# A change to a kernel

A Trainium2 kernel in raw Bass. Each change is traced through the code before it is run; then its result is given, and at the end why.

## The inputs

From the reference program:

~~~python
D_MODEL = 1024
BATCH = 1
SEQ = 1024
DEPTH = 1
D_MIX = D_MODEL
A_GROUPS = 8
A_GROUP_DIM = 64
A_WIDTH = A_GROUPS * A_GROUP_DIM
A_CONV = 3
DN_HEADS = 4
DN_HEAD_DIM = 128
DN_WIDTH = DN_HEADS * DN_HEAD_DIM
DN_CONV = 4
CHUNK = 64
D_FF = 2816
FF_CONV = 3
P_IN = 3 * A_WIDTH + 4 * DN_WIDTH + 2 * DN_HEADS
N_MOD = 6
EPS = 1e-6
kernel_name = "hybrid_shortconv_gdn_convffn_adaln"
_drawn_inputs = setup_inputs
def setup_inputs(seed: int = 0) -> dict:
    key = jax.random.key(seed)
    ks = jax.random.split(key, 20)
    f32 = jnp.float32
    def nrm(k, shape, s):
        return jax.random.normal(k, shape, f32) * s
    def gain(k, shape):
        return 1.0 + 0.02 * jax.random.normal(k, shape, f32)
    dt = jnp.exp(jax.random.uniform(ks[10], (DEPTH, DN_HEADS), f32, math.log(1e-3), math.log(1e-1)))
    return {
        'x': nrm(ks[0], (BATCH, SEQ, D_MODEL), 1.0),
        'c': nrm(ks[1], (BATCH, D_MODEL), 1.0),
        'ada_w': nrm(ks[2], (DEPTH, D_MODEL, N_MOD * D_MODEL), 0.5 * D_MODEL ** -0.5),
        'ada_b': nrm(ks[3], (DEPTH, N_MOD * D_MODEL), 0.02),
        'norm1_w': gain(ks[4], (DEPTH, D_MODEL)),
        'w_in': nrm(ks[5], (DEPTH, D_MODEL, P_IN), D_MODEL ** -0.5),
        'conv_a_w': nrm(ks[6], (DEPTH, A_CONV, A_WIDTH), A_CONV ** -0.5),
        'norm_a_w': gain(ks[7], (DEPTH, A_WIDTH)),
        'conv_qkv_w': nrm(ks[8], (DEPTH, DN_CONV, 3 * DN_WIDTH), DN_CONV ** -0.5),
        'a_log': jnp.log(jax.random.uniform(ks[9], (DEPTH, DN_HEADS), f32, 1.0, 16.0)),
        'dt_bias': dt + jnp.log(-jnp.expm1(-dt)),
        'norm_dn_w': gain(ks[11], (DEPTH, DN_HEAD_DIM)),
        'w_out': nrm(ks[12], (DEPTH, D_MIX, D_MODEL), D_MIX ** -0.5),
        'norm2_w': gain(ks[13], (DEPTH, D_MODEL)),
        'w_up': nrm(ks[14], (DEPTH, D_MODEL, 2 * D_FF), D_MODEL ** -0.5),
        'conv_ff_w': nrm(ks[15], (DEPTH, FF_CONV, 2 * D_FF), FF_CONV ** -0.5),
        'w_down': nrm(ks[16], (DEPTH, D_FF, D_MODEL), D_FF ** -0.5),
        'norm_f_w': gain(ks[17], (D_MODEL,)),
    }
def setup_inputs(seed=0):
    import zlib
    import numpy as np
    out = dict(_drawn_inputs(seed))
    spreads = {}
    factors = {'norm1_w': 6.676,
     'norm_a_w': 8.0,
     'a_log': 3.026,
     'norm_dn_w': 8.0,
     'norm2_w': 8.0,
     'norm_f_w': 2.887}
    for name, (base, spread) in spreads.items():
        noise = np.random.default_rng([zlib.crc32(name.encode()), seed]).standard_normal(out[name].shape)
        drawn = base * np.exp(spread * noise) if base else spread * noise
        out[name] = __import__('jax').numpy.asarray(drawn.astype(out[name].dtype))
    for name, factor in factors.items():
        out[name] = (out[name] * factor).astype(out[name].dtype)
    return out
~~~

## The kernel

This version passes the check below. Parts that the changes do not touch are left out, as marked.

~~~python
import math
from contextlib import ExitStack
import concourse.bass as bass
from concourse import mybir
F32 = mybir.dt.float32
F32R = mybir.dt.float32r
ALU = mybir.AluOpType
ACT = mybir.ActivationFunctionType
AX_X = mybir.AxisListType.X
P = 128
KIB = 1024
BANK = 512
def ds(start, n):
    return bass.ds(start, n)
def build_program(nc, x, c, ada_w, ada_b, norm1_w, w_in, conv_a_w, norm_a_w, conv_qkv_w, a_log,
# ... lines 16 to 20 left out
    NH = a_log.shape[1]
    KT = D // P
    TT = L // P
# ... lines 24 to 27 left out
    GROUP = 64
    LEVELS = 7
    SUB = 16
    NB = P // SUB
    assert (L, D, AT, NH, DNW) == (1024, 1024, 4, 4, NH * P) and FT % 2 == 0
    ctx = ExitStack()
    with ctx:
        base = 16512 + 64
# ... lines 36 to 49 left out
        def small(name, shape, dt=F32):
            n = 4 * math.prod(shape)
            t = sb(name, cursor[0], shape, dt)
            cursor[0] += (n + 31) // 32 * 32
            assert cursor[0] <= 229344, cursor
            return t
        ident = small("ident", [P])
        ones = small("ones", [P])
        causal = small("causal", [P])
# ... lines 59 to 61 left out
        B_LEVELS = list(range(int(math.log2(SUB)), LEVELS))
        LB = len(B_LEVELS)
# ... lines 64 to 81 left out
        ba = small("ba", [TT, 2 * NH])
        w_ba = small("w_ba", [KT, 2 * NH])
        gate_rows = small("gate_rows", [2, NH])
        g = small("g", [TT, NH])
        beta = small("beta", [TT, NH])
        neg_beta = small("neg_beta", [TT, NH])
        tmp_g = sb("tmp_g", o_w + 52 * KIB + 4 * LEVELS * P, [TT, NH])
        tmp_m = sb("tmp_m", o_w + 52 * KIB + 4 * LEVELS * P + 128, [TT, NH])
        gate_by_head = sb("gate_by_head", cursor[0] - 4 * (TT * NH * 3 + 2 * NH + KT * 2 * NH + TT * 2 * NH),
# ... lines 91 to 97 stand in the diff
        rows_b = sb("rows_b", o_w + 24 * KIB + 512, [P])
        rows_c = sb("rows_c", o_w + 24 * KIB + 1024, [P])
# ... lines 100 to 114 left out
        ada_sum = small("ada_sum", [6, P])
        p1 = sb("p1", o_sum, [BANK])
        def dn(name, n, slots=None):
            shape = [NH, P] if slots is None else [slots, NH, P]
            return sb(name, o_w + 2 * n * KIB, shape)
# ... lines 120 to 126 stand in the diff
        um = dn("um", 9, 2)
        um_done = dn("um_done", 11)
        kg = dn("kg", 12, 2)
        qd = dn("qd", 14, 2)
        att = dn("att", 16, 2)
        kd = dn("kd", 18, 2)
        rr = dn("rr", 20)
        vn = dn("vn", 21)
        st = dn("st", 22)
# ... lines 136 to 139 left out
        lower_lanes = sb("lower_lanes", o_w + 30 * KIB, [2, SUB, SUB])
# ... lines 141 to 185 left out
        grid_dram = nc.dram_tensor("grid_dram", [2, NH * TT, P], F32).ap()
# ... lines 187 to 189 left out
        def bank(n, count=1, width=None):
            v = ps[:, n:n + count, :].rearrange("p b n -> p (b n)")
            return v if width is None else v.rearrange("p (q n) -> p q n", n=width)
        def sem(name):
            return ctx.enter_context(nc.semaphore(name))
        def sems(name, count):
            return [sem(f"{name}{n}") for n in range(count)]
        class s:
# ... lines 198 to 212 left out
            tile_mm = sem("tile_mm")
            wo_raw_in = sem("wo_raw_in")
            dn_kc = sem("dn_kc")
# ... lines 216 to 251 left out
            dn_egb = sem("dn_egb")
            dn_kg = sem("dn_kg")
            dn_o = sem("dn_o")
            dn_qd = sem("dn_qd")
# ... lines 256 to 279 left out
            k_norm = sem("k_norm")
# ... lines 281 to 283 left out
            q_norm = sem("q_norm")
            z_taken = sems("z_taken", 2)
# ... lines 286 to 292 stand in the diff
            dn_kdec = sem("dn_kdec")
            dn_o_copied = sem("dn_o_copied")
            dn_t1 = sem("dn_t1")
            dn_t1_copied = sem("dn_t1_copied")
# ... lines 297 to 302 left out
            diag_moved = sem("diag_moved")
            lane_step = sem("lane_step")
# ... lines 305 to 323 left out
            gate_step = sem("gate_step")
# ... lines 325 to 365 left out
        AX, AC, AB, K, Q, V, Z = range(7)
# ... lines 367 to 382 left out
        def nth(pos, j):
            return j * NPOS + pos + 1
        def slot_free(pos, j):
            before = [p for p in range(pos) if W_SLOT[p] == W_SLOT[pos]]
            if before:
# ... lines 388 to 394 stand in the diff
        L_DONE = L_LOWER + 2 * (SUB - 1)
        (M_GRID, M_GATES) = (16, 32)
# ... lines 397 to 401 left out
        def wait_reuse(engine, sem, value):
            if not (isinstance(value, int) and value <= 0):
                engine.wait_ge(sem, value)
# ... lines 405 to 468 left out
        SUM_STEPS = 6
# ... lines 470 to 475 left out
        def _(sp):
# ... lines 477 to 501 left out
            sp.dma_start(gate_rows[:, 0, :], a_log.to_broadcast([P, NH])).then_inc(s.gate_rows_in, 16)
            sp.dma_start(gate_rows[:, 1, :], dt_bias.to_broadcast([P, NH])).then_inc(s.gate_rows_in, 16)
# ... lines 504 to 507 left out
            def load_w(pos, j):
# ... lines 509 to 512 left out
                else:
                    wait(s.w_lo_done, slot_free(pos, j))
                sp.dma_start(w_raw[:, slot, :, :],
                             columns).then_inc(raw_in(slot), 16)
            def load_ada(b, j):
                first = GT1 * P + (j * 8 + b) * P
                if b < 2:
                    wait(s.ada_mm, j)
                else:
                    wait(s.ada_summed, j * 8 + b - 1)
# ... lines 523 to 531 stand in the diff
                    load_w(AX, j + 1)
            load_w(AX, 0)
            sp.wait_ge(s.norm_lo, LO2)
            sp.wait_ge(s.norm_lo_odd, UNITS // 2)
            sp.wait_ge(s.ba_mm, UNITS)
# ... lines 537 to 547 stand in the diff
                sp.dma_start(kk_dram[hd, :, 0:P * P].rearrange("n (r c) -> r n c", c=P),
                             kk_rows[hd][:, :, :]).then_inc(s.diag_moved, 16)
            sp.wait_ge(s.diag_moved, M_KK_OUT)
            sp.wait_ge(s.w_lo_done, NH * NPOS)
            for m in range(2):
                blocks = kk_dram[2 * m:2 * m + 2, :, :].rearrange("h n (b e) -> (h n b) e", e=SUB * P + SUB)
                sp.dma_start(kk_lanes[:, m, :, :],
                             blocks[:, 0:SUB * P].rearrange("l (r c) -> l r c", c=P)[:, :, 0:SUB]
                             ).then_inc(s.diag_moved, 16)
            sp.wait_ge(s.lane_step, L_DONE)
            sp.dma_start(inv_dram.rearrange("(m h) n b r c -> (h n b) m (r c)", m=2),
                         inv_lanes[:, :, :, :].rearrange("p m r c -> p m (r c)")).then_inc(s.diag_moved, 16)
# ... lines 560 to 565 stand in the diff
                sp.dma_start(inv_rows[:, hd, 1:TT, :], inv_v[:, hd, 1:TT, :]).then_inc(s.diag_moved, 16)
            sp.wait_ge(s.mod_taken, NH)
            for n, column in enumerate((GT1, GT2)):
                sp.dma_start(gate_dram[n].rearrange("(k p) -> p k", p=P), mod[:, column:column + KT],
                             allow_slow_non_contiguous=True).then_inc(s.rows_moved, 16)
            sp.wait_ge(s.tile_mm, NH * NPOS)
            for k in range(KT):
                sp.dma_start(wo_raw_of(k), wout_v[:, k, :].rearrange("p (a n) -> p a n", n=BANK)
                             ).then_inc(s.wo_raw_in, 16)
            sp.wait_ge(s.ada_mm, NH)
# ... lines 576 to 581 stand in the diff
            sp.wait_ge(s.out_mm, 2 * TT)
            def load_up(f):
                raw, arrived = w_up_raw[f % 2], s.up_raw_in[f % 2]
# ... lines 585 to 639 left out
        def _(pool):
# ... lines 641 to 646 left out
            built(pool.affine_select(out=ident[:, :], in_=ident[:, :], compare_op=ALU.not_equal, fill=1.0,
                                     base=0, pattern=[[-1, P]], channel_multiplier=1))
# ... lines 649 to 652 left out
            built(pool.affine_select(out=causal[:, :], in_=ones[:, :], compare_op=ALU.is_ge, fill=0.0,
                                     base=0, pattern=[[1, P]], channel_multiplier=-1))
            gv = group_ones[:, :].rearrange("p (a n) -> p a n", n=GROUP)
            ov = ones[:, :].rearrange("p (a n) -> p a n", n=GROUP)
            built(pool.affine_select(out=gv, in_=ov, compare_op=ALU.is_ge, fill=0.0,
                                     base=0, pattern=[[-GROUP, P // GROUP], [0, GROUP]], channel_multiplier=1))
            built(pool.affine_select(out=gv, in_=gv, compare_op=ALU.is_ge, fill=0.0,
                                     base=GROUP - 1, pattern=[[GROUP, P // GROUP], [0, GROUP]],
                                     channel_multiplier=-1))
# ... lines 662 to 676 left out
            for n, width in enumerate((4, 2, 1)):
                pool.wait_ge(s.ada_first_step, n + 1)
                pool.tensor_tensor(a[:, 0:width, :], a[:, 0:width, :], a[:, width:2 * width, :],
                                   ALU.add).then_inc(s.ada_first_step, 1)
# ... lines 681 to 683 left out
            def ada_block(b, j):
                a, done = ada_raw[:, b % 2, :, :], (j * 8 + b) * 3
                pool.wait_ge(s.ada_in[b % 2], 16 * (4 * j + b // 2 + 1))
                pool.tensor_tensor(a, a, c_act[:, :].unsqueeze(2).to_broadcast([P, KT, P]),
                                   ALU.mult).then_inc(s.ada_step, 1)
                pool.wait_ge(s.ada_step, done + 1)
                pool.tensor_tensor(a[:, 0:4, :], a[:, 0:4, :], a[:, 4:8, :], ALU.add).then_inc(s.ada_step, 1)
                pool.wait_ge(s.ada_step, done + 2)
                pool.tensor_tensor(a[:, 0:2, :], a[:, 0:2, :], a[:, 2:4, :], ALU.add).then_inc(s.ada_step, 1)
                pool.wait_ge(s.ada_step, done + 3)
# ... lines 694 to 702 stand in the diff
                    proj_lo(AX, j + 1)
# ... lines 704 to 716 stand in the diff
                pool.tensor_tensor(qd[:, slot, :, :], q_t[:, :, ds(n * P, P)], egb[:, :, :],
                                   ALU.mult).then_inc(s.dn_qd, 1)
            def ya_lo(k):
                pool.wait_ge(s.ya_hi, k + 1)
                pool.tensor_tensor(h[:, :, 1, ds(k, 1), :].rearrange("p t a n -> p (a t) n"),
                                   a_t[:, ds(k, 1), :].rearrange("p a (t n) -> p (a t) n", n=P),
                                   h[:, :, 0, ds(k, 1), :].bitcast(F32).rearrange("p t a n -> p (a t) n"),
                                   ALU.subtract).then_inc(s.ya_lo, 1)
# ... lines 725 to 727 left out
            def yb_lo(hd):
                pool.wait_ge(s.yb_hi, hd + 1)
                pool.tensor_tensor(h[:, :, 1, AT + hd, :], q_t[:, hd, :].rearrange("p (t n) -> p t n", n=P),
                                   h[:, :, 0, AT + hd, :].bitcast(F32), ALU.subtract).then_inc(s.yb_lo, 1)
# ... lines 732 to 734 left out
            for index, lev in enumerate(B_LEVELS):
# ... lines 736 to 739 left out
                built(pool.affine_select(out=m, in_=m, compare_op=ALU.is_ge, fill=0.0, base=-b,
                                         pattern=[[-2 * b, nb], [0, b]], channel_multiplier=1))
                built(pool.affine_select(out=m, in_=m, compare_op=ALU.is_ge, fill=0.0, base=2 * b - 1,
                                         pattern=[[2 * b, nb], [0, b]], channel_multiplier=-1))
            m = level_mask[:, LB, :].rearrange("p (b n) -> p b n", n=SUB)
            built(pool.memset(m, 1.0))
            built(pool.affine_select(out=m, in_=m, compare_op=ALU.is_ge, fill=0.0, base=0,
                                     pattern=[[-SUB, NB], [0, SUB]], channel_multiplier=1))
            built(pool.affine_select(out=m, in_=m, compare_op=ALU.is_ge, fill=0.0, base=SUB - 1,
                                     pattern=[[SUB, NB], [0, SUB]], channel_multiplier=-1))
# ... lines 750 to 844 left out
        def _(act):
# ... lines 846 to 871 left out
            for u in range(UNITS):
                wait(s.norm_hf, u + 1)
                act.activation(unit(h, 0, u), hf_unit(u), ACT.Copy).then_inc(s.norm_hi, 1)
            wait(s.gates_in, 1)
            act.activation(tmp_g[:, :, :], tmp_g[:, :, :], ACT.Exp).then_inc(s.gate_act, 1)
            act.activation(beta[:, :, :], ba[:, :, 0:NH], ACT.Exp, scale=-1.0).then_inc(s.gate_act, 1)
            wait(s.gate_rows_in, 32)
            act.activation(gate_rows[:, 0, :], gate_rows[:, 0, :], ACT.Exp).then_inc(s.gate_act, 1)
            wait(s.gate_act, 1)
            act.activation(tmp_g[:, :, :], tmp_g[:, :, :], ACT.Ln, bias=one_col[:, 0:1]).then_inc(s.gate_act, 1)
            def tap(dst, src, weights, col, done):
                act.activation(dst, src, ACT.Copy, scale=weights[:, ds(col, 1)]).then_inc(done, 1)
            def inverse_norm(n, scale, bias):
# ... lines 885 to 887 left out
                if bias is None:
                    act.activation(sq[:, :], sq[:, :], ACT.Exp, scale=-0.5).then_inc(s.stat_rs, 1)
                else:
# ... lines 891 to 896 stand in the diff
                proj_hi(AC, j, j * NPOS)
                wait(s.tile_mm, j * NPOS + 1)
                act.activation(flat(a_t, j), bank(T_BANK[AX], 2), ACT.Copy).then_inc(s.ax_taken, 1)
# ... lines 900 to 902 left out
                proj_hi(K, j)
# ... lines 904 to 907 left out
                wait(s.tile_mm, j * NPOS + 4)
# ... lines 909 to 916 left out
                wait(s.tile_mm, j * NPOS + 5)
                tap(flat(q_t, j), bank(T_BANK[Q], 2), col_b, C_QKV + 3 * 3 * NH + j, s.conv_tapped)
                proj_hi(Z, j)
                wait(s.conv_step, 11 * j + 8)
                act.activation(flat(q_t, j), flat(q_t, j), ACT.Silu).then_inc(s.silu_done, 1)
                wait(s.tile_mm, j * NPOS + 6)
                tap(flat(v_t, j), bank(T_BANK[V], 2), col_b, C_QKV + 3 * 3 * NH + 2 * NH + j, s.conv_tapped)
                inverse_norm(3 * j + 1, 1.0, None)
# ... lines 925 to 930 stand in the diff
                                       bank(KK_BANK[index], 2), ACT.Copy).then_inc(s.kk_copied, 1)
# ... lines 932 to 940 stand in the diff
                for half in range(2):
                    act.activation(flat(z_t, j)[:, half * BANK:(half + 1) * BANK], bank(T_BANK[Z] + half),
# ... lines 943 to 947 left out
            def dn_vc(n):
                wait_reuse(act, s.dn_r, n)
# ... lines 950 to 975 stand in the diff
                if c:
                    act.wait_ge(s.dn_o, n - 1)
                    act.activation(q_t[:, :, ds((n - 2) * P, P)], bank(7, 1, P), ACT.Copy).then_inc(s.dn_o_copied, 1)
                if b:
                    act.wait_ge(s.dn_b, (n - 1) * B_STEPS + 3 * (LB - 1))
                    wait_reuse(act, s.dn_v, n - 1)
                    act.activation(um_done[:, :, 0:P // 2], um[:, 1 - slot, :, 0:P // 2],
                                   ACT.Copy).then_inc(s.dn_um_copied, 1)
            def ya_hi(k):
                act.activation(h[:, :, 0, ds(k, 1), :].rearrange("p t a n -> p (a t) n"),
                               a_t[:, ds(k, 1), :].rearrange("p a (t n) -> p (a t) n", n=P),
                               ACT.Copy).then_inc(s.ya_hi, 1)
            def wo_hi(k):
                wait(s.wo_gated, k + 1)
                act.activation(wo_part(k)[:, 0, :].rearrange("p (a n) -> p a n", n=BANK), wo_raw_of(k),
                               ACT.Copy).then_inc(s.wo_hi, 1)
            wait(s.tile_mm, NH * NPOS)
# ... lines 993 to 1210 left out
        def _(dve):
# ... lines 1212 to 1301 left out
            def conv_tap(dst, src, weight, lag, done):
                dve.scalar_tensor_tensor(out=dst[:, lag:L], in0=src[:, 0:L - lag], scalar=weight,
                                         in1=dst[:, lag:L], op0=ALU.mult, op1=ALU.add).then_inc(done, 1)
            def conv4(j, dst, src, kind):
# ... lines 1306 to 1311 left out
                conv_tap(dst, src, col_b[:, ds(col + 3 * NH, 1)], 2, s.conv_step)
                dve.wait_ge(s.conv_step, steps + 2)
                conv_tap(dst, src, col_b[:, ds(col, 1)], 3, s.conv_step)
            def squares_lo(store, j, n):
                dve.wait_ge(*((s.ya_raw, j + 1), (s.silu_done, 3 * j + 1), (s.silu_done, 3 * j + 2))[n])
                dve.wait_ge(*((s.q_norm, j), (s.ya_norm, j + 1), (s.k_norm, j + 1))[n])
                dve.tensor_tensor(sq[:, :], flat(store, j), flat(store, j), ALU.mult).then_inc(s.sq_raw, 1)
                dve.wait_ge(s.sq_raw, 3 * j + n + 1)
# ... lines 1320 to 1325 stand in the diff
                gates = gate_lanes[:, 0, :, :]
                dve.tensor_tensor(lower_lanes[:, :, :, :], gates.unsqueeze(2).to_broadcast([P, 2, SUB, SUB]),
                                  gates.unsqueeze(3).to_broadcast([P, 2, SUB, SUB]),
                                  ALU.subtract).then_inc(s.lane_step, 1)
            def lane_beta():
                dve.wait_ge(s.lane_step, L_EXP)
                dve.tensor_tensor(lower_lanes[:, :, :, :], lower_lanes[:, :, :, :],
                                  gate_lanes[:, 1, :, :].unsqueeze(3).to_broadcast([P, 2, SUB, SUB]),
                                  ALU.mult).then_inc(s.lane_step, 1)
                dve.wait_ge(s.lane_step, L_SCALED)
                dve.wait_ge(s.tile_mm, NH * NPOS)
                dve.memset(inv_lanes[:, :, :, :], 0.0).then_inc(s.lane_step, 1)
                dve.wait_ge(s.lane_step, L_CLEAR)
                dve.memset(inv_lanes[:, :, :, :].rearrange("p m r c -> p m (r c)")[:, :, ::SUB + 1],
                           1.0).then_inc(s.lane_step, 1)
            def lane_inverse():
                dve.wait_ge(s.diag_moved, M_KK_IN)
                dve.wait_ge(s.lane_step, L_IDENT)
                dve.tensor_tensor(lower_lanes[:, :, :, :], lower_lanes[:, :, :, :], kk_lanes[:, :, :, :],
                                  ALU.mult).then_inc(s.lane_step, 1)
                for j in range(SUB - 1):
                    done = L_LOWER + 2 * j
                    rows, cols = SUB - 1 - j, j + 1
                    tmp = sub_tmp[:, :, 0:rows * cols].rearrange("p m (c i) -> p m c i", i=rows)
                    below = inv_lanes[:, :, 0:cols, j + 1:SUB]
                    dve.wait_ge(s.lane_step, done)
                    dve.tensor_tensor(tmp, inv_lanes[:, :, 0:cols, j:j + 1].to_broadcast([P, 2, cols, rows]),
                                      lower_lanes[:, :, j:j + 1, j + 1:SUB].to_broadcast([P, 2, cols, rows]),
                                      ALU.mult).then_inc(s.lane_step, 1)
                    dve.wait_ge(s.lane_step, done + 1)
                    dve.tensor_tensor(below, below, tmp, ALU.subtract).then_inc(s.lane_step, 1)
            def proj_round(j, last):
                if last:
# ... lines 1359 to 1364 stand in the diff
                dve.wait_ge(s.conv_tapped, 4 * j + 1)
                conv_tap(flat(a_t, j), cx[:, :], col_a[:, ds(C_CA + AT + j, 1)], 1, s.conv_step)
                dve.wait_ge(s.conv_step, 11 * j + 1)
                conv_tap(flat(a_t, j), cx[:, :], col_a[:, ds(C_CA + j, 1)], 2, s.conv_step)
                dve.wait_ge(s.conv_step, 11 * j + 2)
                dve.wait_ge(s.tile_mm, j * NPOS + 3)
                dve.tensor_tensor(flat(a_t, j), bank(T_BANK[AB], 2), flat(a_t, j), ALU.mult).then_inc(s.ya_raw, 1)
                squares_lo(a_t, j, 0)
                conv4(j, flat(k_t, j), bank(T_BANK[K], 2), 1)
                dve.wait_ge(s.stat_rs, 3 * j + 1)
                dve.scalar_tensor_tensor(out=flat(a_t, j), in0=flat(a_t, j), scalar=col_a[:, ds(C_NA + j, 1)],
                                         in1=sq[:, :], op0=ALU.mult, op1=ALU.mult).then_inc(s.ya_norm, 1)
                squares_lo(k_t, j, 1)
# ... lines 1378 to 1383 stand in the diff
                squares_lo(q_t, j, 2)
                if last:
# ... lines 1386 to 1388 left out
                dve.tensor_tensor(mod[:, ds(GT1 + j * 8, 8)], bank(6)[:, 0:8],
                                  col_a[:, ds(C_ADAB + GT1 + j * 8, 8)], ALU.add).then_inc(s.mod_taken, 1)
# ... lines 1391 to 1399 left out
            def by_head(t):
                return t.unsqueeze(2).to_broadcast([P, NH, P])
            def chunk_cols(t, n):
                return t[:, ds(n, 1), :].rearrange("p a h -> p (a h)")
            def all_heads(t):
                return t[:, :].unsqueeze(1).to_broadcast([P, NH, P])
            def level_b(n, slot, index, part):
                lev, mm_count, done = B_LEVELS[index], n * LB + index + 1, n * B_STEPS + 3 * index
# ... lines 1408 to 1416 left out
                if lev < LEVELS - 1:
                    tt = halves(tm[:, slot, :, :], lev)[:, 0, :, :]
                    dve.tensor_tensor(tt, tt, compact(bank(5)[:, 0:2 * P], lev), ALU.subtract).then_inc(s.dn_b, 1)
                    dve.tensor_tensor(u, u, u_update, ALU.subtract).then_inc(s.dn_b, 1)
                else:
                    wait_reuse(dve, s.dn_v, n)
                    dve.tensor_tensor(halves(um_done[:, :, :], lev)[:, 1, :, :], u, u_update,
                                      ALU.subtract).then_inc(s.dn_b, 1)
            def spread(n, slot):
                dve.wait_ge(s.diag_moved, M_INV_FIRST if isinstance(n, int) and n == 0 else M_INV_REST)
                wait_reuse(dve, s.dn_b, (n - 1) * B_STEPS)
                wait_reuse(dve, s.dn_um_copied, n - 1)
                dve.tensor_tensor(um[:, slot, :, :].rearrange("p h (b i) -> p h b i", i=SUB),
                                  inv_rows[:, :, ds(n, 1), :].to_broadcast([P, NH, NB, SUB]),
                                  level_mask[:, LB:LB + 1, :].rearrange("p a (b i) -> p a b i", i=SUB)
                                  .to_broadcast([P, NH, NB, SUB]), ALU.mult).then_inc(s.dn_um, 1)
            def dn_step(n, slot, a, b, c):
                done = n * A_STEPS
                def after(step):
                    dve.wait_ge(s.dn_a, done + step)
                if a and not (isinstance(n, int) and n == 0):
                    spread(n, slot)
# ... lines 1439 to 1454 stand in the diff
                    dve.wait_ge(s.dn_dec, n + 1)
                    dve.tensor_tensor(dec[:, :, :], dec[:, :, :], all_heads(causal), ALU.mult).then_inc(s.dn_a, 1)
                if b:
                    level_b(n - 1, 1 - slot, 1, "P")
                if a:
                    after(A_MASK)
                    dve.wait_ge(s.dn_kk, n + 1)
                    dve.tensor_tensor(lt[:, slot, :, :], bank(1, 1, P), dec[:, :, :], ALU.mult).then_inc(s.dn_a, 1)
# ... lines 1463 to 1467 left out
                if a:
                    after(A_LT0)
                    dve.tensor_tensor(lt[:, slot, :, :], lt[:, slot, :, :], by_head(chunk_cols(beta, n)),
                                      ALU.mult).then_inc(s.dn_a, 1)
# ... lines 1472 to 1478 left out
                if a:
                    dve.wait_ge(s.dn_kt, n + 1)
                    wait_reuse(dve, s.dn_o, n - 1)
                    dve.tensor_tensor(att[:, slot, :, :], bank(2, 1, P), dec[:, :, :], ALU.mult).then_inc(s.dn_a, 1)
                if c and not (isinstance(n, int) and n == TT + 1):
                    dve.wait_ge(s.dn_s, n - 1)
                    for hd in range(NH):
                        dve.scalar_tensor_tensor(out=st[:, hd, :], in0=st[:, hd, :], scalar=cdec[:, slot, hd:hd + 1],
                                                 in1=bank(6, 1, P)[:, hd, :], op0=ALU.mult,
                                                 op1=ALU.add).then_inc(s.dn_st, 1)
                if b:
                    level_b(n - 1, 1 - slot, 2, "T")
                if a:
                    dve.wait_ge(s.dn_kdec, n + 1)
                    wait_reuse(dve, s.dn_s, n - 1)
# ... lines 1494 to 1499 stand in the diff
            dve.memset(st[:, :, :], 0.0).then_inc(s.dn_st, NH)
            dve.wait_ge(s.masks_ready, 1)
# ... lines 1502 to 1511 left out
            def wo_lo(k):
                dve.wait_ge(s.wo_hi, k + 1)
                dve.tensor_tensor(wo_part(k)[:, 1, :].rearrange("p (a n) -> p a n", n=BANK), wo_raw_of(k),
                                  wo_part(k)[:, 0, :].bitcast(F32).rearrange("p (a n) -> p a n", n=BANK),
                                  ALU.subtract).then_inc(s.wo_lo_late, 1)
            def yb_lo(hd):
                dve.wait_ge(s.yb_hi, hd + 1)
                dve.tensor_tensor(h[:, :, 1, AT + hd, :], q_t[:, hd, :].rearrange("p (t n) -> p t n", n=P),
                                  h[:, :, 0, AT + hd, :].bitcast(F32), ALU.subtract).then_inc(s.yb_lo, 1)
# ... lines 1521 to 1544 left out
            def late_sums(tt):
# ... lines 1546 to 1548 left out
                done = SUM_STEPS * i
# ... lines 1550 to 1684 left out
        def _(pe):
# ... lines 1686 to 1752 left out
            def kk_blocks(index):
                hd = KK_ORDER[index]
                pe.wait_ge(s.k_norm, hd + 1)
                if index < 2:
                    pe.wait_ge(s.stat_ln, 3 * NH - 1)
                    pe.wait_ge(s.mod_taken, NH - 1)
                    pe.wait_ge(s.lane_step, L_TAKEN)
# ... lines 1760 to 1764 left out
                    mm = pe.matmul(dst[:, n, :], keys, keys, start=True, stop=True)
                mm.then_inc(s.kk_mm, 1)
# ... lines 1767 to 1773 stand in the diff
                for half in range(2):
                    if half and between is not None:
                        between()
                    pe.wait_ge(*free[half])
                    mm = three_pass(bank(T_BANK[pos] + half),
                                    [(w_split[:, slot, 0, k, :], w_split[:, slot, 1, k, :],
                                      h_half(0, k, half), h_half(1, k, half)) for k in range(KT)])
                mm.then_inc(s.tile_mm, 1)
# ... lines 1782 to 1826 left out
            def level_t(lev, um_, pm, t_bank, done):
# ... lines 1828 to 1838 left out
                mm.then_inc(done, 1)
            def level_b(n, slot, index, part):
                done = n * B_STEPS + 3 * index
                if part == "P":
                    if index == 0:
                        pe.wait_ge(s.dn_t1_copied, n + 1)
                        pe.wait_ge(s.dn_a, n * A_STEPS + A_LT)
                    wait_reuse(pe, s.dn_b, done)
                    level_p(lt[:, slot, :, :], tm[:, slot, :, :], 4, s.dn_p_b)
                else:
# ... lines 1849 to 1860 stand in the diff
                    pe.wait_ge(s.dn_vc, n - 1)
                    pe.wait_ge(s.dn_kg, n - 1)
                    pe.wait_ge(s.dn_st, NH * (n - 1))
                    for hd in range(NH):
                        pe.transpose(bank(6, 1, P)[:, hd, :], vc[:, hd, :], ident[:, :])
# ... lines 1866 to 1870 left out
                if a:
                    pe.wait_ge(s.dn_kc, n + 1)
                    wait_reuse(pe, s.dn_a, (n - 1) * A_STEPS + A_LT0)
# ... lines 1874 to 1882 left out
                if a:
                    wait_reuse(pe, s.dn_a, n * A_STEPS)
                    pe.wait_ge(s.q_norm, NH)
                    heads(bank(2, 1, P), kc, q_t[:, :, ds(n * P, P)])
                if b:
                    level_b(n - 1, 1 - slot, 1, "T")
                if a:
                    for hd in range(NH):
# ... lines 1891 to 1897 stand in the diff
                if c:
                    pe.wait_ge(s.dn_vn, n - 1)
                    pe.wait_ge(s.dn_qd, n - 1)
# ... lines 1901 to 2067 left out
~~~

## The check

Each version is built for the chip and then run in the instruction-level simulator with its race detector on. The run must end, and the outputs must be finite and agree with the reference within bounds. A version can fail by a data race, a semaphore race, a deadlock, NaN or inf, wrong values, a read of memory that it has not written, or a refusal by the build. The simulator fills memory that was never written with NaN and refuses most reads of bytes that still belong to an earlier tile.

## Change 1, to the kernel above

~~~diff
--- before.py
+++ after.py
@@ -91,7 +91,7 @@
                        [2, NH * TT])
         gate_lanes = sb("gate_lanes", cursor[0] - 4 * (TT * NH * 3 + 2 * NH + KT * 2 * NH), [2, 2, SUB])
         gate_grid = sb("gate_grid", o_w + 54 * KIB, [2, P])
-        gc = small("gc", [NH])
+        gate_sums = small("gate_sums", [NH, TT])
         kdec = small("kdec", [NH])
         cdec = small("cdec", [2, NH])
         rows_a = sb("rows_a", o_w + 24 * KIB, [P])
@@ -120,7 +120,7 @@
         kc = dn("kc", 0)
         egb = dn("egb", 1)
         dec = dn("dec", 2)
-        pm_a = dn("pm_a", 3)
+        gate_bc = dn("gate_bc", 3)
         pm_b = dn("pm_b", 4)
         lt = dn("lt", 5, 2)
         tm = dn("tm", 7, 2)
@@ -286,7 +286,6 @@
             dn_p_b = sem("dn_p_b")
             dn_gb = sem("dn_gb")
             dn_kt = sem("dn_kt")
-            dn_cum = sem("dn_cum")
             dn_a = sem("dn_a")
             dn_rr = sem("dn_rr")
             dn_dec = sem("dn_dec")
@@ -388,7 +387,7 @@
                 return nth(before[-1], j)
             last = max(p for p in range(NPOS) if W_SLOT[p] == W_SLOT[pos])
             return nth(last, j) - NPOS if pos == AX else j * NPOS
-        (A_DIAG, A_SUM, A_DIFF, A_MIN, A_KDIFF, A_MASK, A_LT0, A_LT, A_ATT, A_KD, A_CDEC) = range(1, 12)
+        (A_DIFF, A_MIN, A_KDIFF, A_MASK, A_LT0, A_LT, A_ATT, A_KD, A_CDEC) = range(1, 10)
         A_STEPS = A_CDEC
         B_STEPS = 3 * LB - 1
         (L_GRID, L_TAKEN, L_DIFF, L_MASKED, L_EXP, L_SCALED, L_CLEAR, L_IDENT, L_LOWER) = range(1, 10)
@@ -523,9 +522,26 @@
                 sp.dma_start(ada_raw[:, b % 2, :, :],
                              ada_v[:, :, ds(first, P)]).then_inc(
                                  s.ada_in[b % 2], 16)
+            def load_gates(n):
+                wait_reuse(sp, s.dn_egb, n)
+                wait_reuse(sp, s.dn_a, (n - 1) * A_STEPS + A_KDIFF)
+                sp.dma_start(gate_bc[:, :, :], grid_dram[0].rearrange("(a h t) n -> a h t n", a=1, t=TT)[:, :, n, :]
+                             .to_broadcast([P, NH, P])).then_inc(s.dn_gb, 16)
             def projection_loads(j, last):
                 for pos in range(1, NPOS):
+                    if last and pos == Q:
+                        sp.wait_ge(s.lane_step, L_TAKEN)
+                        sp.dma_start(grid_dram.rearrange("a r n -> r a n"), gate_grid[0:NH * TT, :, :]
+                                     ).then_inc(s.diag_moved, 16)
+                    if last and pos == V:
+                        sp.wait_ge(s.diag_moved, M_GRID)
+                        sp.dma_start(gate_lanes[:, :, :, :],
+                                     grid_dram.rearrange("a (m r) (b i) -> (r b) a m i", m=2, i=SUB)
+                                     ).then_inc(s.diag_moved, 16)
                     load_w(pos, j)
+                    if last and pos == Z:
+                        sp.wait_ge(s.tile_mm, nth(K, j))
+                        load_gates(0)
                     for b in ADA_AFTER[pos - 1]:
                         load_ada(b, j)
                 if not last:
@@ -537,11 +553,6 @@
             with sp.Fori(0, NH - 1) as j:
                 projection_loads(j, False)
             projection_loads(NH - 1, True)
-            sp.wait_ge(s.lane_step, L_TAKEN)
-            sp.dma_start(grid_dram.rearrange("a r n -> r a n"), gate_grid[0:NH * TT, :, :]).then_inc(s.diag_moved, 16)
-            sp.wait_ge(s.diag_moved, M_GRID)
-            sp.dma_start(gate_lanes[:, :, :, :], grid_dram.rearrange("a (m r) (b i) -> (r b) a m i", m=2, i=SUB)
-                         ).then_inc(s.diag_moved, 16)
             sp.wait_ge(s.lane_step, L_DIFF)
             for index, hd in enumerate(KK_ORDER):
                 sp.wait_ge(s.kk_copied, index + 1)
@@ -560,6 +571,7 @@
             sp.wait_ge(s.diag_moved, M_INV_OUT)
             inv_v = inv_dram.rearrange("h n b c i -> (b c) h n i")
             sp.dma_start(inv_rows[:, :, 0, :], inv_v[:, :, 0, :]).then_inc(s.diag_moved, 16)
+            load_gates(1)
             sp.wait_ge(s.diag_moved, M_INV_FIRST)
             sp.wait_ge(s.dn_um, 1)
             for hd in range(NH):
@@ -576,6 +588,8 @@
             sp.wait_ge(s.rows_moved, 32)
             sp.dma_start(gate_row[:, :], gate_dram[0].rearrange("(a n) -> a n", a=1).to_broadcast([P, D])
                          ).then_inc(s.rows_moved, 16)
+            for n in range(2, TT):
+                load_gates(n)
             for tt in range(0, TT, 2):
                 sp.wait_ge(*((s.dn_kc, TT) if tt < TH else (s.dn_vc, TT)))
                 sp.dma_start(x2[:, tt:tt + 2, :], x_pairs[:, tt:tt + 2, :]).then_inc(x_in(tt), 16)
@@ -694,9 +708,16 @@
                 if b == 0:
                     pool.wait_ge(s.ada_mm, j)
                 pool.tensor_tensor(ada_columns_of(b), a[:, 0, :], a[:, 1, :], ALU.add).then_inc(s.ada_summed, 1)
+            def lane_triangle():
+                pool.wait_ge(s.lane_step, L_DIFF)
+                pool.affine_select(out=lower_lanes[:, :, :, :], in_=lower_lanes[:, :, :, :], compare_op=ALU.is_ge,
+                                   fill=-30000.0, base=-1, pattern=[[0, 2], [-1, SUB], [1, SUB]],
+                                   channel_multiplier=0).then_inc(s.lane_step, 1)
             def proj_round(j, last):
                 for pos in range(1, NPOS):
                     proj_lo(pos, j)
+                    if last and pos == Z:
+                        lane_triangle()
                     for b in ADA_AFTER[pos - 1]:
                         ada_block(b, j)
                 if not last:
@@ -704,13 +725,10 @@
             with pool.Fori(0, NH - 1) as j:
                 proj_round(j, False)
             proj_round(NH - 1, True)
-            pool.wait_ge(s.lane_step, L_DIFF)
-            pool.affine_select(out=lower_lanes[:, :, :, :], in_=lower_lanes[:, :, :, :], compare_op=ALU.is_ge,
-                               fill=-30000.0, base=-1, pattern=[[0, 2], [-1, SUB], [1, SUB]],
-                               channel_multiplier=0).then_inc(s.lane_step, 1)
             def dn_a(n, slot):
                 wait_reuse(pool, s.dn_r, n - 1)
                 pool.wait_ge(s.dn_egb, n + 1)
+                pool.wait_ge(s.dn_kc, n + 1)
                 pool.tensor_tensor(kg[:, slot, :, :], kc[:, :, :], egb[:, :, :], ALU.mult).then_inc(s.dn_kg, 1)
                 wait_reuse(pool, s.dn_o, n - 1)
                 pool.wait_ge(s.q_norm, NH)
@@ -891,6 +909,17 @@
                     act.activation(sq[:, :], sq[:, :], ACT.Exp, scale=-0.5, bias=bias[:, 0:1]).then_inc(s.stat_rs, 1)
             def flat(store, j):
                 return store[:, ds(j, 1), :].rearrange("p a n -> p (a n)")
+            def decays(n):
+                act.wait_ge(s.dn_gb, 16 * (n + 1))
+                wait_reuse(act, s.dn_qd, n)
+                wait_reuse(act, s.dn_kg, n)
+                wait_reuse(act, s.dn_a, n * A_STEPS)
+                act.activation(egb[:, :, :], gate_bc[:, :, :], ACT.Exp).then_inc(s.dn_egb, 1)
+            def key_decays(n):
+                act.wait_ge(s.dn_a, n * A_STEPS + A_MIN)
+                act.activation(dec[:, :, :], dec[:, :, :], ACT.Exp).then_inc(s.dn_dec, 1)
+                act.wait_ge(s.dn_a, n * A_STEPS + A_KDIFF)
+                act.activation(kdec[:, :], kdec[:, :], ACT.Exp).then_inc(s.dn_kdec, 1)
             def squares_of(store, j, n):
                 act.activation(sq_hi[:, :], flat(store, j), ACT.Square).then_inc(s.sq_hi_done, 1)
             def proj_round(j, last):
@@ -925,6 +954,10 @@
                 if not last:
                     proj_hi(AX, j + 1)
                 else:
+                    act.wait_ge(s.lane_step, L_MASKED)
+                    act.activation(lower_lanes[:, :, :, :], lower_lanes[:, :, :, :], ACT.Exp).then_inc(s.lane_step, 1)
+                    decays(0)
+                    key_decays(0)
                     for index, hd in enumerate(KK_ORDER):
                         act.wait_ge(s.kk_mm, index + 1)
                         act.activation(kk_rows[hd][:, :, :].rearrange("p t n -> p (t n)"),
@@ -932,9 +965,6 @@
                 wait(s.silu_done, 3 * j + 2)
                 wait(s.k_norm, j + 1)
                 squares_of(q_t, j, 2)
-                if last:
-                    act.wait_ge(s.lane_step, L_MASKED)
-                    act.activation(lower_lanes[:, :, :, :], lower_lanes[:, :, :, :], ACT.Exp).then_inc(s.lane_step, 1)
                 wait(s.conv_step, 11 * j + 11)
                 act.activation(flat(v_t, j), flat(v_t, j), ACT.Silu).then_inc(s.silu_done, 1)
                 wait(s.tile_mm, j * NPOS + 7)
@@ -950,26 +980,18 @@
                 act.activation(vc[:, :, :], v_t[:, :, ds(n * P, P)], ACT.Copy).then_inc(s.dn_vc, 1)
             def dn_step(n, slot, a, b, c):
                 if a:
-                    wait_reuse(act, s.dn_p_b, LB * (n - 1))
-                    act.activation(lt[:, slot, :, :], g[:, ds(n, 1), :].rearrange("p a h -> p (a h)").unsqueeze(2)
-                                   .to_broadcast([P, NH, P]), ACT.Copy).then_inc(s.dn_gb, 1)
                     wait_reuse(act, s.dn_kt, n)
                     wait_reuse(act, s.dn_kg, n)
                     act.activation(kc[:, :, :], k_t[:, :, ds(n * P, P)], ACT.Copy).then_inc(s.dn_kc, 1)
-                    act.wait_ge(s.dn_cum, n + 1)
-                    wait_reuse(act, s.dn_qd, n)
-                    wait_reuse(act, s.dn_a, n * A_STEPS)
-                    act.activation(egb[:, :, :], bank(0, 1, P), ACT.Exp).then_inc(s.dn_egb, 1)
+                    if not (isinstance(n, int) and n == 0):
+                        decays(n)
                 if c:
                     act.wait_ge(s.dn_r, n - 1)
                     act.activation(rr[:, :, :], bank(6, 1, P), ACT.Copy).then_inc(s.dn_rr, 1)
                 if b:
                     dn_vc(n - 1)
-                if a:
-                    act.wait_ge(s.dn_a, n * A_STEPS + A_MIN)
-                    act.activation(dec[:, :, :], dec[:, :, :], ACT.Exp).then_inc(s.dn_dec, 1)
-                    act.wait_ge(s.dn_a, n * A_STEPS + A_KDIFF)
-                    act.activation(kdec[:, :], kdec[:, :], ACT.Exp).then_inc(s.dn_kdec, 1)
+                if a and not (isinstance(n, int) and n == 0):
+                    key_decays(n)
                 if a:
                     act.wait_ge(s.dn_t1, n + 1)
                     act.activation(tm[:, slot, :, :], bank(0, 1, P), ACT.Copy).then_inc(s.dn_t1_copied, 1)
@@ -1320,6 +1342,18 @@
                 dve.wait_ge(s.sq_hi_done, 3 * j + n + 1)
                 dve.tensor_tensor(sq_lo[:, :], sq[:, :], sq_hi[:, :].bitcast(F32),
                                   ALU.subtract).then_inc(s.sq_ready, 1)
+            def chunk_gates(n):
+                done, sums = n * A_STEPS, gate_sums[:, :, ds(n, 1)]
+                dve.wait_ge(s.dn_gb, 16 * (n + 1))
+                if isinstance(n, int) and n == 0:
+                    dve.wait_ge(s.gate_step, 11)
+                wait_reuse(dve, s.dn_a, done)
+                dve.tensor_tensor(dec[:, :, :], gate_bc[:, :, :], sums.to_broadcast([P, NH, P]),
+                                  ALU.subtract).then_inc(s.dn_a, 1)
+                dve.wait_ge(s.dn_a, done + A_DIFF)
+                dve.tensor_scalar(dec[:, :, :], dec[:, :, :], 0.0, None, ALU.min).then_inc(s.dn_a, 1)
+                dve.tensor_tensor(kdec[:, :].unsqueeze(2), gate_bc[:, :, P - 1:P], sums,
+                                  ALU.subtract).then_inc(s.dn_a, 1)
             def lane_gates():
                 dve.wait_ge(s.diag_moved, M_GATES)
                 dve.wait_ge(s.w_lo_done, NH * NPOS)
@@ -1359,6 +1393,8 @@
                     dve.wait_ge(s.lane_step, L_GRID)
                     dve.tensor_copy(gate_grid[0:NH * TT, :, :].rearrange("p a n -> p (a n)"),
                                     bank(7)[0:NH * TT, 0:2 * P]).then_inc(s.lane_step, 1)
+                    dve.tensor_copy(gate_sums[:, :, :].rearrange("p h t -> p (h t)"),
+                                    bank(7)[:, 2 * P:2 * P + NH * TT]).then_inc(s.gate_step, 1)
                 dve.wait_ge(s.ax_taken, j + 1)
                 dve.wait_ge(s.tile_mm, j * NPOS + 2)
                 dve.tensor_tensor(cx[:, :], bank(T_BANK[AC], 2), flat(a_t, j), ALU.mult).then_inc(s.cx_ready, 1)
@@ -1378,6 +1414,7 @@
                 conv4(j, flat(q_t, j), bank(T_BANK[Q], 2), 0)
                 if last:
                     lane_gates()
+                    chunk_gates(0)
                 conv4(j, flat(v_t, j), bank(T_BANK[V], 2), 2)
                 dve.wait_ge(s.stat_rs, 3 * j + 2)
                 dve.tensor_tensor(flat(k_t, j), flat(k_t, j), sq[:, :], ALU.mult).then_inc(s.k_norm, 1)
@@ -1439,16 +1476,8 @@
                 if b:
                     level_b(n - 1, 1 - slot, 0, "P")
                 if a:
-                    dve.wait_ge(s.dn_egb, n + 1)
-                    dve.tensor_tensor(pm_a[:, :, :], bank(0, 1, P), all_heads(ident), ALU.mult).then_inc(s.dn_a, 1)
-                    after(A_DIAG)
-                    dve.tensor_reduce(gc[:, :], pm_a[:, :, :], AX_X, ALU.add).then_inc(s.dn_a, 1)
-                    after(A_SUM)
-                    dve.tensor_tensor(dec[:, :, :], bank(0, 1, P), by_head(gc[:, :]), ALU.subtract).then_inc(s.dn_a, 1)
-                    after(A_DIFF)
-                    dve.tensor_scalar(dec[:, :, :], dec[:, :, :], 0.0, None, ALU.min).then_inc(s.dn_a, 1)
-                    dve.tensor_tensor(kdec[:, :], bank(0, 1, P)[:, :, P - 1], gc[:, :],
-                                      ALU.subtract).then_inc(s.dn_a, 1)
+                    if not (isinstance(n, int) and n == 0):
+                        chunk_gates(n)
                 if b:
                     level_b(n - 1, 1 - slot, 0, "T")
                 if a:
@@ -1494,6 +1523,7 @@
                     dve.tensor_tensor(kd[:, slot, :, :], bank(3, 1, P), by_head(kdec[:, :]),
                                       ALU.mult).then_inc(s.dn_a, 1)
                     wait_reuse(dve, s.dn_st, NH * n)
+                    dve.wait_ge(s.dn_egb, n + 1)
                     dve.tensor_copy(cdec[:, slot, :], egb[:, :, P - 1]).then_inc(s.dn_a, 1)
             dve.wait_ge(s.tile_mm, NH * NPOS)
             dve.wait_ge(s.ada_mm, NH)
@@ -1767,7 +1797,9 @@
             def gate_rows_turned():
                 pe.wait_ge(s.gates_ready, 1)
                 pe.matmul(bank(7)[0:NH * TT, 0:P], gate_by_head[:, 0, :], causal[:, :], start=True, stop=True)
-                pe.transpose(bank(7)[0:NH * TT, P:2 * P], gate_by_head[:, 1, :], ident[:, :]).then_inc(s.lane_step, 1)
+                pe.transpose(bank(7)[0:NH * TT, P:2 * P], gate_by_head[:, 1, :], ident[:, :])
+                pe.matmul(bank(7)[:, 2 * P:2 * P + NH * TT], causal[:, :], gate_by_head[:, 0, :],
+                          start=True, stop=True).then_inc(s.lane_step, 1)
             def proj_tile(pos, j, free, between=None):
                 slot = W_SLOT[pos]
                 pe.wait_ge(s.w_lo_done, nth(pos, j))
@@ -1849,12 +1881,6 @@
                     pe.wait_ge(s.dn_b, done + 1)
                     level_t(B_LEVELS[index], um[:, slot, :, :], pm_b, 5, s.dn_t_b)
             def dn_step(n, slot, a, b, c):
-                if a:
-                    pe.wait_ge(s.dn_gb, n + 1)
-                    wait_reuse(pe, s.dn_t1_copied, n)
-                    for hd in range(NH):
-                        mm = pe.matmul(bank(0, 1, P)[:, hd, :], lt[:, slot, hd, :], causal[:, :], start=True, stop=True)
-                    mm.then_inc(s.dn_cum, 1)
                 if b:
                     level_b(n - 1, 1 - slot, 0, "P")
                 if c:
@@ -1891,7 +1917,7 @@
                         mm = pe.transpose(bank(3, 1, P)[:, hd, :], kc[:, hd, :], ident[:, :])
                     mm.then_inc(s.dn_kt, 1)
                     pe.wait_ge(s.dn_um, n + 1)
-                    pe.wait_ge(s.dn_a, n * A_STEPS + A_KDIFF)
+                    wait_reuse(pe, s.dn_t1_copied, n)
                     for hd in range(NH):
                         mm = pe.transpose(bank(0, 1, P)[:, hd, :], um[:, slot, hd, :], ident[:, :])
                     mm.then_inc(s.dn_t1, 1)
~~~

### Trace

1. The hunks in order:
- `gc` [NH] becomes `gate_sums` [NH, TT].
- `pm_a` becomes `gate_bc`, at `dn` index 3, bytes o_w+6 KiB to o_w+8 KiB.
- `dn_cum` is dropped.
- The A constants shrink from 11 to 9.
- SP gains `load_gates`. The grid and lane DMAs move into the last projection round, `load_gates(0)` follows load Z, `load_gates(1)` follows `inv_rows` 0, and 2..7 follow `gate_row`.
- Pool moves the triangle select after `proj_lo(Z)`, and waits `dn_kc` before `kg`.
- ACT gains `decays` and `key_decays`. The lane Exp moves before the KK copies, and the g broadcast into `lt` goes.
- DVE gains `chunk_gates`, a second bank 7 copy, and a `dn_egb` wait before `cdec`.
- PE gains a third product in bank 7, loses the cumulative matmuls in bank 0, and changes the wait before the `um` transposes.

2. Space. `gate_sums` is 32 floats, 128 bytes; `gc` took 32 padded. The growth is 96 bytes. The cursor total cannot be formed from the printed lines, and `gate_lanes` and `gate_by_head` are computed before this allocation, so they do not shift. `gate_lanes` starts 4*(96+8+64)=672 bytes back, exactly at `w_ba`, with 256 bytes. The projection that reads `w_ba` is over once `ba_mm` reaches UNITS, which SP waits before the rounds. Loading it earlier in the last round is harmless.

3. Do the new sums equal the old ones? `causal[p,i]` keeps i-p>=0. The new matmul has lhsT `causal` and rhs `gate_by_head[:,0,:]`, giving out[i,c] = sum over p<=i of g[p,c], a [128,32] result. Columns 256:288 fit in the 512 of bank 7. The columns must be head major: `grid_dram` rows are split `(m r)` with lanes `(r b)`, and the inverse lanes are `(h n b)`, so row = h*8+n. The view `[NH, TT]` and `"(a h t) n"` with t=8 agree. `dec` = cum_i - cum_p, as with `bank(0) - gc`, and `kdec` = cum_127 - cum_p. All three `kdec` operands are [P,4,1]. Values close.

4. Do the several starts in bank 7 hurt? The third start clears written-bits of the bank in all quadrants, but no data, and none of the three products accumulates further. The PSUM page of the Trainium skill says only bits are cleared. DVE waits `L_GRID`, now on the last of the three, so it does not read while PE writes them.

5. Bank 7 second read. The first copy raises `L_TAKEN`=2, the `gate_sums` copy raises `gate_step`. `kk_blocks` for index<2 waits `lane_step` `L_TAKEN`, `stat_ln` 3*NH-1=11 and `mod_taken` 3. Could PE overwrite columns 256:288 before the second copy ends? The eleventh statistic needs `squares_lo(k_t, 3, 1)`, issued on DVE after the second copy, and its `sq_ready` leads to PE and then ACT. The Trainium skill calls the ScalarE/VectorE queues strict FIFO, and the VectorE page says the next op does not start until the pipe empties, with the exception of unheld neighbours. Many dependent DVE operations with their own waits lie between, starting with one that waits on ACT and PE. This closes for the chip, though the chain does not pass through `gate_step`. The line where the earlier ya statistic gets its bank is left out.

6. `gate_step` 11. The earlier increments are left out, so whether the new one is number 11 is not shown. It comes after `L_GRID`, hence after `gates_ready`, so the gate chain is behind it. `chunk_gates(0)` is the only new waiter; later chunks follow it on DVE.

7. SP in the last round. Before Q it waits `L_TAKEN`; DVE reaches that at the top of round 3, which needs only round 2 and `gate_rows_turned`. Before V it waits `diag_moved` 16, met only by the grid store. The lanes load makes 32. The KK stores come after `L_DIFF`, itself after `M_GATES`, so no other increment can meet either wait. `load_gates(0)` reads `grid_dram` after `M_GRID`.

8. Is o_w+2..8 KiB free at `nth(K,3)` = 21+3+1=25? A split slot is 2*8*128*4 = 8 KiB, so `egb`, `dec` and `gate_bc` lie in slot 0 if the split starts at o_w. `W_SLOT` is left out. `slot_free` gives, for a position with no earlier user of its slot, AX `nth(last, j) - NPOS` and others `j * NPOS`; these would be equal if Z were the last user of AX's slot, so Z is elsewhere, and K as the last user is consistent. `kk_rows` placement is left out too.

9. Cycle in the last round? DVE after Q's convolution (`conv_step` 33+8=41) waits `M_GATES` and `w_lo_done` 28. Pool's `proj_lo(Z)` comes before `lane_triangle`, so 28 is reachable. DVE raises `L_DIFF`, then waits `dn_gb` 16, which SP issues before the last ada loads. Pool raises `L_MASKED`. ACT has already done the V tap and `inverse_norm(10)`, then performs Exp, `decays(0)`, and waits `dn_a` 2 and 3. DVE supplies both with no need of ACT in between. Its V convolution needs `conv_tapped` 16, already raised. No cycle.

10. Chunk loop reuse of `gate_bc`. Load n waits `dn_egb` >= n and `dn_a` >= (n-1)*9+3. For n=1: 1 and 3. n=4: 4 and 30. n=7: 7 and 57. Both readers of chunk n-1 are finished. One load is in flight at a time, so waits of 16, 32, ..., 128 are exact. Loads 2..7 follow SP waits on projection, modulation and `spread(0)`, all before chunk 2; the x2 loads waiting `dn_kc` 8 come after them. No cycle.

11. `dn_a` numbering: DIFF 1, MIN 2, KDIFF 3, MASK 4, LT0 5, LT 6, ATT 7, KD 8, CDEC 9. Chunk 0 gives 1..3 in the projection and 4..9 in step 0. Chunk n starts by waiting 9n, so `dec` and `kdec` are free. ACT overwrites `egb` only after `dn_kg` n, `dn_qd` n and `dn_a` 9n, covering kg, qd and cdec reads.

12. Orders removed. Pool used to get `kc` through ACT's order ahead of `dn_egb`; it now waits `dn_kc` n+1. DVE used to read `egb` after a `dn_egb` wait; that wait is restored before `cdec`. Bank 0 now holds only the transpose, guarded by `dn_t1_copied` n. The old ACT guard `dn_p_b` LB*(n-1) for `lt` is gone: DVE now writes `lt` first, after `dn_kk` n+1. PE issued chunk n-2's level P in step n-1, before that kk, and the TensorE page says matmuls complete in program order, so those reads are over.

13. PE's first chunk: banks 1 to 3 hold projection results. ACT raises `dn_kc` 1 after its Silu of V, behind `conv_step` 44, and after its read of Z. Bank 0 waits `dn_um` 1, later still. The lost `dn_gb` wait came from the same ACT position, so nothing is loosened.

14. Weighing. No fault follows from the printed lines. The riskiest new access is the write of `gate_bc`, `egb` and `dec` while Z and V are still projecting; `sp.wait_ge(s.tile_mm, nth(K, j))` closes it provided slot 0's last user is K. Next come the bank 7 second read and the unseen count of 11. Removed orders each have a replacement. The forecast is a pass.

Verdict before the run: it passes the check (chance of passing: 77 in 100).

### Result

The version passed the check. It also gave the right result on a Trainium2 chip.

## Why change 1 passed

A near version failed with a data race:

~~~text
RaceCondition: Single-core race (core 0)
READ(kc_111) without proper synchronization with prior op WRITE(kc_111) which is Activation instruction #146, but this READ is only synchronized with Activation instructions through #140.
Prior Instruction I-2199 : ACT Activation wait:S[k_norm]>=4 out=[dt.float32@kc_111_set:[[512, 128], [1, 512]]] in=[dt.float32@k_t_51_set:[[4096, 128], [1024, 4], [1, 128]], 0, 1, 0] func=ActivationFunctionType.Copy  update:S[dn_kc]++1
[cut]
~~~

From that version to this one:

~~~diff
--- before.py
+++ after.py
@@ -729,4 +729,5 @@
                 wait_reuse(pool, s.dn_r, n - 1)
                 pool.wait_ge(s.dn_egb, n + 1)
+                pool.wait_ge(s.dn_kc, n + 1)
                 pool.tensor_tensor(kg[:, slot, :, :], kc[:, :, :], egb[:, :, :], ALU.mult).then_inc(s.dn_kg, 1)
                 wait_reuse(pool, s.dn_o, n - 1)
~~~

The place most easily broken is Pool's read of `kc` for chunk 0. Before the change ACT issued `act.activation(kc[:, :, :], ...)` ahead of the `egb` Exp, so `dn_egb` at n+1 also covered the `kc` copy of chunk n. The change puts `decays(0)` in the last projection round, while the chunk 0 `kc` copy stays in `dn_step`. From then on `dn_egb` = 1 says nothing about `kc`; for n >= 1 the copy is still issued before `decays(n)`. The line that restores the order is `pool.wait_ge(s.dn_kc, n + 1)`.

The near version differs only by that line. Its message names the write, I-2199, ACT's copy from `k_t` into `kc` with `update:S[dn_kc]++1`, as Activation #146, and a read of `kc` synchronized only through Activation #140. The cut message does not print the reader; it is likely Pool's chunk 0 `kg` multiply, since the added wait guards that.

The rule comes from the message and the code: a wait on one ACT increment orders nothing that ACT issues later. The near version on the chip: not run. There the multiply could take stale bytes of `kc`.

The trace in hindsight. The forecast was right. Step 12 decided it: it finds that Pool used to get `kc` through ACT's order and closes that with the `dn_kc` wait. It does not say that the early `decays(0)` is what breaks the order, for chunk 0 alone. Steps 5, 6, 8 and 13 lean on left-out lines: who writes bank 7 next, the earlier `gate_step` increments behind 11, `W_SLOT` and `kk_rows`, and `T_BANK`. The pass settles in the simulator the early write of `gate_bc`, `egb` and `dec`, and the second bank 7 read. On the chip only the right result is known.

To carry over. When a producer is hoisted for the first trip of a loop, list every buffer its semaphore covered through issue order on that engine, and check that each consumer on another engine now waits for the buffers whose writes stayed behind.
